# A change to a kernel

A Trainium2 kernel in raw Bass. Each change is traced through the code before it is run; then its result is given, and at the end why.

## The inputs

From the reference program:

~~~python
D_MODEL = 1024
BATCH = 1
SEQ = 256
DEPTH = 1
RET_HEADS = 8
RET_DK = 64
RET_DV = 128
RET_CHUNK = 128
DIFF_HEADS = 8
DIFF_DK = 64
DIFF_DV = 2 * DIFF_DK
Q_BLOCK = 128
EPS = 1e-6
RET_QK = RET_HEADS * RET_DK
RET_V = RET_HEADS * RET_DV
DIFF_QK = DIFF_HEADS * 2 * DIFF_DK
DIFF_V = DIFF_HEADS * DIFF_DV
IN_SPLITS = (RET_QK, RET_QK, RET_V, RET_V, DIFF_QK, DIFF_QK, DIFF_V, DIFF_V, D_MODEL, D_MODEL)
N_IN = 2 * RET_QK + 2 * RET_V + 2 * DIFF_QK + 2 * DIFF_V + 2 * D_MODEL
DEPTH_2 = 2
N_A = DEPTH_2 // 2
N_B = DEPTH_2 - N_A
N_HEADS = 16
HEAD_DIM = D_MODEL // N_HEADS
D_FF = 2816
CONV_WIDTH = 31
RMS_EPS = 1e-6
LN_EPS = 1e-5
HALF_STEP = 0.5
_drawn_inputs = setup_inputs
def setup_inputs(seed=0):
    out = dict(first_inputs(seed))
    for name, value in second_inputs(seed + 1).items():
        if name != "x":
            out[name + "_2"] = value
    return out
def setup_inputs(seed=0):
    import zlib
    import numpy as np
    out = dict(_drawn_inputs(seed))
    spreads = {}
    factors = {'ret_norm_g': 8.0,
     'diff_q_norm_g': 8.0,
     'diff_k_norm_g': 8.0,
     'diff_lq1': 200.0,
     'diff_lk1': 46.352,
     'diff_lq2': 8.0,
     'diff_lk2': 8.0,
     'diff_sub_norm_g': 8.0,
     'ffn1_norm_2': 5.305,
     'mix_norm_2': 4.666,
     'ffn2_norm_2': 6.256,
     'conv_b_pw1_2': 32.222,
     'conv_b_dw_2': 22.959,
     'conv_ln_g_2': 19.764,
     'conv_ln_b_2': 39.9,
     'conv_b_pw2_2': 28.198,
     'kv_norm_2': 18.5,
     'final_norm_2': 25.778}
    for name, (base, spread) in spreads.items():
        noise = np.random.default_rng([zlib.crc32(name.encode()), seed]).standard_normal(out[name].shape)
        drawn = base * np.exp(spread * noise) if base else spread * noise
        out[name] = __import__('jax').numpy.asarray(drawn.astype(out[name].dtype))
    for name, factor in factors.items():
        out[name] = (out[name] * factor).astype(out[name].dtype)
    return out
~~~

## The kernel

This version passes the check below. Parts that the changes do not touch are left out, as marked.

~~~python
import math
from contextlib import ExitStack
import numpy as np
import concourse.bass as bass
from concourse import mybir
F32 = mybir.dt.float32
F32R = mybir.dt.float32r
ACT = mybir.ActivationFunctionType
ALU = mybir.AluOpType
AX = mybir.AxisListType
P = 128
T = 256
TT = T // P
D = 1024
KT = D // P
CW = 512
SLOTS = 4
AHEAD = 2
SLAB_K = 4
F = 2816
FW = CW // 2
# ... lines 22 to 36 left out
QR, KR, VR, QD, KD, VD, GR, MR, GD, MD, WR, WD, WO = 0, 1, 2, 4, 6, 8, 10, 12, 14, 16, 18, 20, 22
W_IN_COLS = ([0, 512, 1024, 1536] + [3072, 3584, 4096, 4608, 5120, 5632] + [2048, 2560]
# ... lines 39 to 53 left out
PLACE, SLABS = places()
HIST = TAPS - 1
WINDOW = P + HIST
SPEC_A = P
SPEC_B = 3 * (WINDOW // 2 - 1) + 2 - SPEC_A
SPEC_COLS = 2 * P
# ... lines 60 to 68 left out
    for r, (k, part) in enumerate(spec):
# ... lines 70 to 76 left out
        half, row = divmod(r, P)
# ... lines 78 to 82 left out
GROW = {n: i * KT for i, n in enumerate(GAINS)}
NG = len(GAINS) * KT
# ... lines 85 to 92 left out
def build(nc, A, out):
    with ExitStack() as ctx:
        def sb(name, shape, dt=F32, to=ctx):
            return to.enter_context(nc.sbuf_tensor(name, shape, dt))
        def sem(name):
            return ctx.enter_context(nc.semaphore(name))
        raw = sb("raw", [P, SLOTS, SLAB_K * CW])
        whi = sb("whi", [P, SLOTS, SLAB_K * CW], F32R)
        wlo = sb("wlo", [P, SLOTS, SLAB_K * CW], F32R)
        h = sb("h", [P, TT, D])
        aT = sb("aT", [P, KT, 2, T], F32R)
        aT_hi, aT_lo = aT[:, :, 0, :], aT[:, :, 1, :]
        ident = sb("ident", [P, P])
        gain = sb("gain", [P, NG])
# ... lines 107 to 132 left out
        gain_rows = attw[:, 0:P]
# ... lines 134 to 186 left out
        own_tokens = table[:, 0:SPEC_COLS]
        last_tokens = table[:, SPEC_COLS:2 * SPEC_COLS]
# ... lines 189 to 202 left out
        acc_pair = [ctx.enter_context(nc.psum_tensor(f"acc{p}", [P, TT, CW], F32)) for p in range(2)]
        acc = [[pair[:, t, :] for t in range(TT)] for pair in acc_pair]
        tp_pair = ctx.enter_context(nc.psum_tensor("tp", [P, 2, CW], F32))
        tp = [tp_pair[:, i, :] for i in range(2)]
        att_pair = ctx.enter_context(nc.psum_tensor("att", [P, 2, CW], F32))
        att = [att_pair[:, i, :] for i in range(2)]
        spair = [att_pair, acc_pair[1], tp_pair]
        landed = [sem(f"slab_landed{i}") for i in range(SLOTS)]
        hi_ready = sem("hi_ready")
        lo_ready = sem("lo_ready")
        half_done = sem("half_done")
# ... lines 214 to 219 left out
        tp_ready = sem("tp_ready")
        tp_hi = sem("tp_hi")
        tp_lo = sem("tp_lo")
        norm_g_landed = sem("norm_g_landed")
# ... lines 224 to 230 stand in the diff
        gout_landed = sem("gout_landed")
        pool_ready = sem("pool_ready")
        gain_t = sem("gain_transposed")
        gain_ready = sem("gain_ready")
# ... lines 235 to 255 left out
        fwd_mm = sem("tokens_analysed"); prod_done = sem("spectra_multiplied"); inv_mm = sem("tokens_made_again")
# ... lines 257 to 280 left out
        p1, p2a, pkv, pq, po = PLACE["pw1"], PLACE["pw2"], PLACE["kv"], PLACE["q"], PLACE["o"]
# ... lines 282 to 293 left out
        def _(sp_):
            def x_half(n, landed_):
                cols = slice(n * CW, (n + 1) * CW)
                for t in range(TT):
                    sp_.dma_start(h[:, t, cols], A["x"][0, t * P:(t + 1) * P, cols]).then_inc(landed_, 16)
            x_half(0, x_left)
            def load(k, top, bottom, halves=2):
                if k >= SLOTS:
                    sp_.wait_ge(lo_ready, k - SLOTS + 1)
# ... lines 303 to 309 stand in the diff
                for s, (col, half) in enumerate(order):
                    cols = slice(col, col + CW)
                    load(k0 + s, rows(w, 4 * half, 2, cols), rows(w, 4 * half + 2, 2, cols))
            def gated_pair(k, wg, wu, col, half):
                load(k, rows(wg, 4 * half, 4, col), rows(wu, 4 * half, 4, col), halves=1)
            def ffn(name, wg, wu, wd):
                k0 = PLACE[name].k
                for s, (c, half) in enumerate(pair_order(FC)):
                    gated_pair(k0 + s, wg, wu, slice(c * FW, (c + 1) * FW), half)
                for s in range(DOWN_SLABS):
                    parts = []
                    for q in (2 * s, 2 * s + 1):
                        n, pair = divmod(q, FT // 2)
                        parts.append(rows(wd, 2 * pair, 2, slice(n * CW, (n + 1) * CW)))
# ... lines 324 to 332 stand in the diff
            square(2 * WO, A["w_out"][0], [(c * CW, half) for c, half in order2])
            def ffn_named(name, which, layer):
                ffn(name, A[f"{which}_w_gate_2"][layer], A[f"{which}_w_up_2"][layer], A[f"{which}_w_down_2"][layer])
            ffn_named("ffn1a", "ffn1", 0)
            pw1 = A["conv_w_pw1_2"][0]
            for s, (c, half) in enumerate(pair_order(4)):
                load(p1.k + s, rows(pw1, 4 * half, 4, slice(c * FW, (c + 1) * FW)),
                     rows(pw1, 4 * half, 4, slice(D + c * FW, D + (c + 1) * FW)), halves=1)
# ... lines 341 to 347 left out
            for t in range(TT):
                sp_.wait_ge(out_left, t + 1)
                sp_.wait_ge(out_ready, t + 1)
                sp_.dma_start(out[0, t * P:(t + 1) * P, :], h[:, t, :]).then_inc(out_landed, 16)
            sp_.wait_ge(out_landed, 16 * TT)
        @block.gpsimd
        def _(pool):
# ... lines 355 to 367 left out
            def rsqrt(dst, src, tmp, scale, eps, done):
# ... lines 369 to 372 left out
                nc.gpsimd.tensor_tensor(dst, tmp, e, ALU.pow).then_inc(done, 1)
# ... lines 374 to 397 left out
            for c in range(4):
# ... lines 399 to 401 left out
                if c == 3:
# ... lines 403 to 406 left out
                    for t in range(TT):
                        nc.gpsimd.tensor_scalar(c_r[:, t, :], c_r[:, t, :], rs_half[:, t:t + 1], None,
                                                ALU.mult).then_inc(cr_ready, 1)
# ... lines 410 to 414 left out
            for i in range(DH):
# ... lines 416 to 419 left out
                nc.gpsimd.tensor_scalar(headbias[:, i % 2, :], rel[:, :], 2.0 ** (-8.0 * (i + 1) / DH), None,
                                        ALU.mult).then_inc(db_ready, 1)
# ... lines 422 to 425 left out
            for t in range(TT):
                nc.gpsimd.tensor_scalar(c_d[:, t, :], c_d[:, t, :], rs_half[:, t:t + 1], 1.0 - LAM_INIT,
                                        ALU.mult, ALU.mult).then_inc(cd_ready, 1)
            pool.wait_ge(tp_ready, 16)
# ... lines 430 to 433 left out
            pool.wait_ge(half_done, 2 * p1.k)
            pool.dma_start(pbias[:, :, 0:FW], A["conv_b_pw1_2"][0:1, 0:D].rearrange("a (c n) -> a c n", n=FW)
                           .to_broadcast([P, 4, FW])).then_inc(conv_dma, 16)
            pool.dma_start(pbias[:, :, FW:CW], A["conv_b_pw1_2"][0:1, D:2 * D].rearrange("a (c n) -> a c n", n=FW)
                           .to_broadcast([P, 4, FW])).then_inc(conv_dma, 16)
# ... lines 439 to 443 left out
            for t in range(TT):
                pool.dma_start(spec[SPEC_B:SPEC_B + 1, 1, t, :], A["conv_b_dw_2"][0:1, :]).then_inc(taps_landed, 16)
# ... lines 446 to 453 left out
            pool.wait_ge(half_done, 2 * pq.k)
# ... lines 455 to 468 left out
            residual_rs(RS_F2B)
            pool.dma_start(g_out[:, :], A["final_norm_2"].rearrange("(a n) -> a n", a=1)
                           .to_broadcast([P, D])).then_inc(gout_landed, 16)
        @block.tensor
        def _(pe):
            mm_ = nc.tensor.matmul
            def natural(Tx, kt, t):
                return Tx[:, kt, t * P:(t + 1) * P]
            def part(banks, Th, Tl, slot, pos, kts, t, first_, last_, tokens=natural, split=None):
                for j, kt in enumerate(kts):
                    if split and t == 0:
                        pe.wait_ge(*split(kt))
                    cols = slice((pos + j) * CW, (pos + j + 1) * CW)
                    hi_, lo_ = whi[:, slot, cols], wlo[:, slot, cols]
                    mm_(banks[t][:, :], tokens(Th, kt, t), hi_, start=first_ and j == 0, stop=False)
                    mm_(banks[t][:, :], tokens(Tl, kt, t), hi_, start=False, stop=False)
                    last = mm_(banks[t][:, :], tokens(Th, kt, t), lo_, start=False,
                               stop=last_ and j == len(kts) - 1)
                return last
            def slab(k, g, half, Th, Tl, tokens=natural, split=None):
                if half == 0 and g >= 2:
                    pe.wait_ge(acc_free, 2 * (g - 1))
                pe.wait_ge(lo_ready, k + 1)
                for t in range(TT):
                    part(acc[g % 2], Th, Tl, k % SLOTS, 0, range(4 * half, 4 * half + 4), t,
                         half == 0, half == 1, tokens, split).then_inc(half_done, 1)
            def turned_slab(k, g, half, tiles=range(CW // P)):
                if half == 0:
                    pe.wait_ge(acc_free, 2 * (g - 1))
                pe.wait_ge(lo_ready, k + 1)
                slot = k % SLOTS
                for f in tiles:
                    bank, n = divmod(f, FW // P)
                    dst = acc[g % 2][bank][:, n * T:(n + 1) * T]
# ... lines 503 to 511 left out
                    if n == 1:
                        last.then_inc(half_done, 1)
            def wide_slab(k, name, c, half):
                w = PLACE[name]
                pe.wait_ge(lo_ready, k + 1)
                slot = k % SLOTS
                for up in range(2):
# ... lines 519 to 531 left out
                    last.then_inc(half_done, 1)
# ... lines 533 to 540 left out
            def fill(b, src, kts):
                if b >= 2:
                    pe.wait_ge(tp_lo, b - 1)
                for q, kt in enumerate(kts):
                    for t in range(TT):
                        last = nc.tensor.transpose(tp[b % 2][:, q * T + t * P:q * T + (t + 1) * P],
                                                   src(kt, t), ident[:, :])
                last.then_inc(tp_ready, 1)
            def of(buf):
                return lambda kt, t: buf[:, t, kt * P:(kt + 1) * P]
# ... lines 551 to 564 left out
            def ffn_pe(name):
# ... lines 566 to 568 left out
                for s, (c, half) in enumerate(pair_order(FC)):
                    if s == 1:
                        exit_fills(w.b - 2, w.g - 1, 1)
                    pe.wait_ge(tp_lo, w.b - 2 if s < 2 else w.b)
# ... lines 573 to 582 left out
                for s in range(DOWN_SLABS):
                    k = w.k + 2 * FC + s
                    g = w.g + FC + (2 * s) // FC
                    pe.wait_ge(lo_ready, k + 1)
                    n0, q0 = divmod(2 * s, FC)
                    n1, q1 = divmod(2 * s + 1, FC)
                    if n0 == n1:
# ... lines 590 to 592 left out
                        for t in range(TT):
# ... lines 594 to 596 left out
                            part(acc[g % 2], hT_hi, hT_lo, k % SLOTS, 0, range(2 * q0, 2 * q0 + 4), t,
                                 q0 == 0, q1 == FC - 1).then_inc(half_done, 1)
                    else:
# ... lines 600 to 603 left out
                        last.then_inc(half_done, 1)
                        pe.wait_ge(acc_free, 2 * g)
                        for t in range(TT):
                            last = part(acc[(g + 1) % 2], hT_hi, hT_lo, k % SLOTS, 2, range(0, 2), t, True, False)
                        last.then_inc(half_done, 1)
                    if s == 6 and name != "ffn2b":
                        if name in SPREADS:
# ... lines 611 to 622 stand in the diff
            stay_busy(8)
            def ret_scores(m):
                parts = [slice(RDK * e, RDK * (e + 1)) for e in range(2)]
                for e, pr in enumerate(parts):
                    mm_(att[e][:, 0:T], qkT_r[pr, 4 + m, 0:P], qkT_r[pr, m, :], start=True, stop=True)
                for e, pr in enumerate(parts):
                    mm_(att[e][:, T:3 * P], qkT_r[pr, 4 + m, P:T], qkT_r[pr, m, P:T], start=False, stop=True,
                        skip_group_check=True).then_inc(r_score, 1)
            first_order = pair_order(18) + [(c, half) for c in range(18, 24) for half in range(2)]
# ... lines 632 to 652 stand in the diff
                slab(s, c, half, Th, Tl, split=split)
                if s == GAIN_STEP:
                    pe.wait_ge(gains_landed, 16 * (len(GAINS) - 1))
                    pe.wait_ge(tp_lo, 4)
                    nc.tensor.transpose(tp[0][:, 0:NG], gain_rows[0:NG, :], ident[0:NG, 0:NG]).then_inc(gain_t, 1)
# ... lines 658 to 669 left out
                if RET0 < s <= RET0 + RH:
# ... lines 671 to 680 left out
                    mm_(tp[i % 2][:, P:T], pr[:, T:3 * P], v[:, 1, :], start=False, stop=True).then_inc(r_out, 1)
# ... lines 682 to 688 left out
                if DTR0 <= s < DTR0 + 4:
                    for e in range(2):
# ... lines 691 to 696 left out
                        src = rowbuf if i < 4 else rowbuf2
# ... lines 698 to 703 left out
                if DIF0 <= s < DIF0 + DH:
# ... lines 705 to 709 left out
                    for j in range(2):
# ... lines 711 to 713 left out
                        mm_(att[j][:, P:3 * P], qh[:, P:T], kh[:, :], start=True, stop=True).then_inc(d_score, 1)
# ... lines 715 to 725 left out
                if DIF0 + 1 < s <= DIF0 + DH + 1:
# ... lines 727 to 735 left out
                    mm_(tp[1][:, P:T], w3[:, T:3 * P], v[:, 1, :], start=False, stop=True).then_inc(d_out, 1)
# ... lines 737 to 757 left out
            def analyse_taps():
                pe.wait_ge(taps_landed, 16 * 7)
                for half, rows_ in ((0, SPEC_A), (1, SPEC_B)):
                    for q in range(4):
                        at = slice(32 * q, 32 * q + TAPS)
                        last = mm_([att, tp][q // 2][q % 2][0:rows_, half * T:(half + 1) * T],
                                   of_taps[at, half * P:half * P + rows_], taps[at, :], start=True, stop=True)
                last.then_inc(tap_mm, 1)
            def analyse(c):
                pe.wait_ge(glu_done, 2 * c + 2)
                if c < 2:
                    pe.wait_ge(tap_done, 4)
                else:
# ... lines 771 to 787 stand in the diff
                pe.wait_ge(normed, 2 * t + n + 1)
                if t == 1:
                    pe.wait_ge(siluc, 4 * n + 4)
                for j in range(4):
                    kt = 4 * n + j
                    last = nc.tensor.transpose(tp[n][:, j * P:(j + 1) * P], yn[:, t, kt * P:(kt + 1) * P], ident[:, :])
                last.then_inc(yn_tr, 1)
            def pw2_part(t, c, half, kts):
                k = p2a.k + 2 * half + c
                for kt in kts:
                    pe.wait_ge(silo, KT * t + kt + 1)
# ... lines 799 to 801 left out
            for s, (c, half) in enumerate(pair_order(4)):
                if s == 1:
                    exit_fills(p1.b - 2, p1.g - 1, 1)
                pe.wait_ge(tp_lo, p1.b - 2 if s < 2 else p1.b)
                slab(p1.k + s, p1.g + c, half, aT_hi, aT_lo)
                if s == 2:
                    analyse_taps()
                if s in (4, 5):
# ... lines 810 to 822 stand in the diff
                    for c in range(2):
                        if kt == 4 * half:
                            pe.wait_ge(lo_ready, p2a.k + 2 * half + c + 1)
                        last = pw2_part(0, c, half, (kt,))
                        if kt == KT - 1:
# ... lines 828 to 831 left out
            pw2_part(1, 0, 0, range(0, 4)).then_inc(half_done, 2)
            pw2_part(1, 0, 1, range(4, 8)).then_inc(pw2_left, 1)
            pw2_part(1, 1, 0, range(0, 4)).then_inc(half_done, 4)
            exit_fills(p2a.b, p2a.g, 0)
            pw2_part(1, 1, 1, range(4, 8)).then_inc(half_done, 2)
            ffn_pe("ffn2a")
            for s, (c, half) in enumerate(KV_ORDER):
                if s == 1:
                    exit_fills(pkv.b - 2, pkv.g - 1, 1)
                pe.wait_ge(tp_lo, pkv.b - 2 if s < 2 else pkv.b)
# ... lines 842 to 851 left out
            pe.wait_ge(tp_lo, pq.b - 2)
# ... lines 853 to 855 left out
            pe.wait_ge(tp_lo, pq.b)
# ... lines 857 to 895 left out
            def out_part(k, banks, half, t, split=None):
                pe.wait_ge(lo_ready, k + 1)
                part(banks, aT_hi, aT_lo, k % SLOTS, 0, range(4 * half, 4 * half + 4), t,
                     half == 0, half == 1, split=split).then_inc(half_done, 1)
# ... lines 900 to 926 left out
        @block.scalar
        def _(act):
            A_ = nc.scalar.activation
            def cast(k, late=0):
# ... lines 931 to 937 stand in the diff
            def done(k, t):
                act.wait_ge(half_done, 2 * k + t + 1)
            def fill_hi(b, dst, kts, g=None):
                act.wait_ge(tp_ready, b + 1)
                if g is None:
                    A_(dst, tp[b % 2][:, :].rearrange("p (k n) -> p k n", n=T), ACT.Copy).then_inc(tp_hi, 1)
                    return
                for q, kt in enumerate(kts):
                    last = A_(dst[:, kt, :], tp[b % 2][:, q * T:(q + 1) * T], ACT.Copy,
                              scale=gain[:, GROW[g] + kt:GROW[g] + kt + 1])
                last.then_inc(tp_hi, 1)
            def exit_hi(b, half, g):
                for q in range(2):
                    kt = 4 * half + 2 * q
                    fill_hi(b + q, aT_hi, (kt, kt + 1), g)
# ... lines 953 to 968 stand in the diff
                        for t in range(TT):
                            done(2 * c + 1, t)
                            if 2 * (c - QD) + t > 0:
                                act.wait_ge(qk_ss, 2 * (c - QD) + t)
                            A_(squares[:, :], acc[c % 2][t][:, :], ACT.Square, scale=rs[:, RS_X, t:t + 1])\
# ... lines 974 to 986 left out
                if RET0 <= s < RET0 + RH:
# ... lines 988 to 992 left out
                    A_(headbias[:, i % 2, :], rel[:, :], ACT.Exp, scale=LOG_GAMMA[i]).then_inc(rb_ready, 1)
# ... lines 994 to 1001 left out
                if DTR0 < s <= DTR0 + 4:
                    for e in range(2):
                        i = 2 * (s - DTR0 - 1) + e
                        act.wait_ge(dt_fill, i + 1)
                        A_(qkT_d[:, 2 * i:2 * i + 2, :], att[i % 2][:, :].rearrange("p (k n) -> p k n", n=T), ACT.Copy,
                           scale=dqk_s[:, i // 4:i // 4 + 1]).then_inc(dt_done, 1)
                if DIF0 + 1 < s <= DIF0 + DH + 1:
# ... lines 1009 to 1012 left out
                    A_(attT[:, i % 2, :], tp[0][:, 0:3 * P], ACT.Copy).then_inc(d_trc, 1)
# ... lines 1014 to 1018 left out
                if ODT < s <= ODT + 2:
                    for e in range(2):
                        q = 2 * (s - ODT - 1) + e
                        fill_hi(8 + q, aT_hi, (2 * q, 2 * q + 1), "diff_sub_norm_g")
                if s in (2 * WO - 1, 2 * WO + 1):
                    n = (s - 2 * WO + 1) // 2
                    for q in range(2):
                        kt = 4 * n + 2 * q
# ... lines 1027 to 1036 stand in the diff
                if DIF0 < s <= DIF0 + DH:
                    i = s - DIF0 - 1
                    act.wait_ge(d_max, i + 1)
                    for j in range(2):
                        for q in range(2):
                            cols = slice(0, P) if q == 0 else slice(P, 3 * P)
                            n = 2 * j + q
                            last = A_(prob[:, j, cols], prob[:, j, cols], ACT.Exp,
# ... lines 1045 to 1054 left out
            def ffn_act(name, use, gain_in, gain_out):
# ... lines 1056 to 1063 left out
                def silu(c):
                    act.wait_ge(gate_ready, before + c + 1)
                    A_(act_out[:, c % 2, :, :], act_out[:, c % 2, :, :], ACT.Silu).then_inc(silu_made, 1)
                def hidden(c):
                    act.wait_ge(hid_ready, before + c + 1)
                    A_(hT_hi[:, 2 * c:2 * c + 2, :], hid[:, c % 2, :, :], ACT.Copy).then_inc(hid_hi, 1)
# ... lines 1070 to 1094 left out
            def glu_sigmoid(c):
                for t in range(TT):
                    act.wait_ge(acc_free, 2 * (p1.g + c) + t + 1)
                    A_(pre[:, c % 2, t, FW:CW], pre[:, c % 2, t, FW:CW], ACT.Sigmoid).then_inc(glu_sig, 1)
            for s in range(8):
# ... lines 1100 to 1103 left out
                if s == 3:
                    act.wait_ge(tap_mm, 1)
                    for half, rows_ in ((0, SPEC_A), (1, SPEC_B)):
                        for q, pair in enumerate((att_pair, tp_pair)):
                            A_(tap_spec[0:rows_, half, q * CW:(q + 1) * CW].rearrange("p (b n) -> p b n", n=T),
                               pair[0:rows_, :, half * T:(half + 1) * T], ACT.Copy).then_inc(tap_done, 1)
# ... lines 1110 to 1116 left out
            A_(ydev[:, 0:1], ymv[:, 0, 1:2], ACT.Sqrt, bias=ln_eps[:, 0:1]).then_inc(dev_ready, 1)
            nc.scalar.preload_act_table_set("silu_and_others")
            def conv_silu(t, kt):
                act.wait_ge(yn_tr, 2 * t + kt // 4 + 1)
                g_, b_ = GROW["ln_g"] + kt, GROW["ln_b"] + kt
                A_(yT[:, kt, t * P:(t + 1) * P], tp[kt // 4][:, (kt % 4) * P:(kt % 4 + 1) * P], ACT.Silu,
                   scale=gain[:, g_:g_ + 1], bias=gain[:, b_:b_ + 1]).then_inc(siluc, 1)
            def conv_high(t, kt):
                act.wait_ge(siluc, KT * t + kt + 1)
                cols = slice(t * P, (t + 1) * P)
                A_(aT_hi[:, kt, cols], yT[:, kt, cols], ACT.Copy).then_inc(silh, 1)
# ... lines 1128 to 1150 left out
            def stick_out_hi(j):
                act.wait_ge(s_pv, j + 1)
                A_(aT_hi[:, j, :], acc[0][j % 2][:, 0:T], ACT.Copy).then_inc(s_hi, 1)
            for i in range(SH // 2 + 3):
                if i < SH // 2:
                    e = sp_raw[:, i % SP, :, :]
                    act.wait_ge(s_min, i + 1)
                    A_(e, e, ACT.Exp).then_inc(act_step, 1)
                    act.wait_ge(act_step, i + 1)
                    A_(e, e, ACT.Ln, bias=1.0).then_inc(s_ln, 1)
                if 2 <= i < SH // 2 + 2:
                    n = i - 2
                    act.wait_ge(s_arg, n + 1)
                    A_(wexp[:, n % SP, :, :], wexp[:, n % SP, :, :], ACT.Exp).then_inc(s_exp, 1)
# ... lines 1165 to 1180 left out
            def deviation(t, i, n):
                act.wait_ge(sum_ready, t + 1)
                act.wait_ge(last_sq, n)
                A_(last_std[:, t:t + 1], last_ss[:, t, i:i + 1], ACT.Sqrt, bias=last_sum[:, t:t + 1]).then_inc(last_dev, 1)
            def left_out(t):
                act.wait_ge(last_rs, t + 1)
                A_(h[:, t, 0:CW], h[:, t, 0:CW], ACT.Copy, scale=last_scale[:, t:t + 1]).then_inc(out_left, 1)
# ... lines 1188 to 1202 left out
        def _(dve):
# ... lines 1204 to 1210 left out
            def low(k):
                if k >= SLABS:
                    return
                slot = k % SLOTS
                dve.wait_ge(hi_ready, k + 1)
                V.tensor_tensor(wlo[:, slot, :], raw[:, slot, :], whi[:, slot, :].bitcast(F32), ALU.subtract)\
                    .then_inc(lo_ready, 1)
            def done(k, t):
                dve.wait_ge(half_done, 2 * k + t + 1)
            def fill_lo(b, hi_, lo_, kts, g=None):
                dve.wait_ge(tp_hi, b + 1)
                if g is None:
                    V.tensor_tensor(lo_, tp[b % 2][:, :].rearrange("p (k n) -> p k n", n=T), hi_.bitcast(F32),
                                    ALU.subtract).then_inc(tp_lo, 1)
                    return
                for q, kt in enumerate(kts):
                    last = V.scalar_tensor_tensor(lo_[:, kt, :], tp[b % 2][:, q * T:(q + 1) * T],
                                                  gain[:, GROW[g] + kt:GROW[g] + kt + 1],
                                                  hi_[:, kt, :].bitcast(F32), ALU.mult, ALU.subtract)
                last.then_inc(tp_lo, 1)
# ... lines 1231 to 1254 left out
            def out_scaled(dst, g, k, scale):
                for t in range(TT):
                    done(k, t)
                    V.tensor_scalar(dst(t), acc[g % 2][t][:, :], scale[:, t:t + 1], None, ALU.mult)\
                        .then_inc(acc_free, 1)
# ... lines 1260 to 1275 stand in the diff
            for s in range(2 * FIRST_CHUNKS):
                if s == 3:
                    dve.wait_ge(rs_ready, 1)
                for c in (0, 1, 2, 3, 8, 9):
                    if s == (c + 3 if c < 2 else 2 * c + 2):
                        dst = {0: qk_r, 1: qk_r, 2: v_r, 3: v_r, 8: qk_r, 9: qk_r}[c]
                        out_scaled(lambda t: dst[:, t, (c % 2) * CW:(c % 2 + 1) * CW], c,
# ... lines 1283 to 1289 left out
                for c in range(GR, GR + 8):
                    if s == 2 * c + 2:
                        cols = slice((c % 2) * CW, (c % 2 + 1) * CW)
                        for t in range(TT):
                            dve.wait_ge(act_read, act_base[c] + t + 1)
                            if c in (MR, MR + 1, MD, MD + 1):
                                sig = sig_r if c < GD else sig_d
# ... lines 1297 to 1301 left out
                            dst = gated if c < MR else v_r[:, t, cols]
# ... lines 1303 to 1312 left out
                if RET0 < s <= RET0 + RH:
# ... lines 1314 to 1320 left out
                    V.scalar_tensor_tensor(attT[:, i % 2, T:3 * P], att[i % 2][:, T:3 * P], RDK ** -0.5,
                                           headbias[:, i % 2, 0:P], ALU.mult, ALU.mult).then_inc(r_prob, 1)
                if DIF0 < s <= DIF0 + DH:
# ... lines 1324 to 1336 left out
                    V.tensor_scalar(nmx[:, i % 2, :], mx[:, i % 2, :], -1.0, None, ALU.mult).then_inc(d_max, 1)
# ... lines 1338 to 1351 left out
                for c in range(WR, WR + 4):
                    if s == 2 * c + 2:
                        cols = slice((c % 2) * CW, (c % 2 + 1) * CW)
                        for t in range(TT):
# ... lines 1356 to 1359 left out
                            else:
                                step(V.tensor_tensor(gated, acc[c % 2][t][:, :], sig_d[:, t, cols], ALU.mult))
                                sync()
                                V.tensor_tensor(h[:, t, cols], gated, h[:, t, cols], ALU.add).then_inc(acc_free, 1)
                                dve.wait_ge(acc_free, 2 * c + t + 1)
                if s == 2 * WO + 2:
                    dve.wait_ge(x_again, 16 * TT)
# ... lines 1367 to 1376 stand in the diff
                if s == LAM_STEP:
                    dve.wait_ge(small_landed, 16 * 8)
                    step(V.tensor_scalar(dqk_s[:, 0:1], dqk_g[:, 0:1], DDK ** -0.5, None, ALU.mult))
                    step(V.tensor_copy(dqk_s[:, 1:2], dqk_g[:, 1:2]))
                    for i in range(2):
                        sync()
                        step(V.tensor_tensor_reduce(lprod[:, :], lvec[:, 2 * i, :], lvec[:, 2 * i + 1, :], 1.0, 0.0,
                                                    ALU.mult, ALU.add, lsum[:, i:i + 1]))
# ... lines 1385 to 1390 left out
                if s == GAIN_STEP + 1:
                    dve.wait_ge(gain_t, 2)
                    V.tensor_copy(gain[:, KT:NG], tp[0][:, KT:NG]).then_inc(gain_ready, 1)
                for c in range(QD, QD + 4):
                    if s == 2 * c + 2:
                        dst = rowbuf if c < KD else rowbuf2
                        for t in range(TT):
                            dve.wait_ge(qk_rs, 2 * (c - QD) + t + 1)
                            V.scalar_tensor_tensor(heads8(dst[:, t, (c % 2) * CW:(c % 2 + 1) * CW]),
                                                   heads8(acc[c % 2][t][:, :]), rs[:, RS_X, t:t + 1],
                                                   r_qk[:, t, c - QD, :].unsqueeze(2).to_broadcast([P, 8, DDK]),
                                                   ALU.mult, ALU.mult).then_inc(acc_free, 1)
# ... lines 1403 to 1446 left out
            def ffn_dve(name, use, gain_in, gain_out, enter):
# ... lines 1448 to 1451 left out
                def summed(c):
                    k = w.k + 2 * c + 1 if c else w.k + 2
                    gate, up = act_out[:, c % 2, :, :], hid[:, c % 2, :, :]
                    dve.wait_ge(lo_ready, k + AHEAD + 1)
                    if c:
# ... lines 1457 to 1460 left out
                        V.tensor_tensor(gate, gate, spread, ALU.mult).then_inc(gate_ready, 1)
# ... lines 1462 to 1464 left out
                    else:
                        done(k, 1)
                        one = [acc[w.g % 2][bank].rearrange("p (f n) -> p f n", n=T) for bank in range(2)]
                        V.tensor_tensor(gate, one[0], spread, ALU.mult).then_inc(gate_ready, 1)
# ... lines 1469 to 1475 left out
                def hidden(c):
                    dve.wait_ge(hid_hi, before + c + 1)
                    tiles = slice(2 * c, 2 * c + 2)
                    V.tensor_tensor(hT_lo[:, tiles, :], hid[:, c % 2, :, :], hT_hi[:, tiles, :].bitcast(F32),
                                    ALU.subtract).then_inc(hid_lo, 1)
# ... lines 1481 to 1504 left out
                for s in range(1, DOWN_SLABS):
                    if s == 6:
                        dve.wait_ge(rs_down_ready, use + 1)
                        residual(w.g + FC, 0, rs_down[:, use, :],
                                 lambda t: dve.wait_ge(half_done, 2 * (w.k + 2 * FC + 5) + 1),
# ... lines 1510 to 1528 left out
            def glu(c):
                for t in range(TT):
                    dve.wait_ge(glu_sig, 2 * c + t + 1)
                    V.tensor_tensor(u[:, t, c * FW:(c + 1) * FW], pre[:, c % 2, t, 0:FW], pre[:, c % 2, t, FW:CW],
                                    ALU.mult).then_inc(glu_done, 1)
            def multiply(c):
# ... lines 1535 to 1538 left out
                for half, rows_ in ((0, SPEC_A), (1, SPEC_B)):
                    V.tensor_tensor(spec[0:rows_, half, :, cols],
                                    [att, tp][c % 2][half][0:rows_, :].rearrange("p (t n) -> p t n", n=FW),
                                    tap_spec[0:rows_, half, cols].unsqueeze(1).to_broadcast([rows_, TT, FW]),
                                    ALU.mult).then_inc(prod_done, 1)
# ... lines 1544 to 1575 left out
            def normalise(t, n):
                V.tensor_scalar(yn[:, t, n * CW:(n + 1) * CW], y_banks(t)[n][:, :], ymv[:, t, 0:1], yrs[:, t:t + 1],
                                ALU.subtract, ALU.mult).then_inc(normed, 1)
            def conv_low(t, kt):
                dve.wait_ge(silh, KT * t + kt + 1)
                cols = slice(t * P, (t + 1) * P)
                V.tensor_tensor(aT_lo[:, kt, cols], yT[:, kt, cols], aT_hi[:, kt, cols].bitcast(F32), ALU.subtract)\
                    .then_inc(silo, 1)
            conv_stats(0, 0)
            conv_stats(0, 1)
            conv_variance(0)
            dve.wait_ge(dev_ready, 1)
            step(V.reciprocal(yrs[:, 0:1], ydev[:, 0:1]))
            sync()
# ... lines 1590 to 1603 stand in the diff
                conv_low(1, kt)
            def pw2_residual(t, n):
                cols = h[:, t, n * CW:(n + 1) * CW]
                return V.tensor_tensor(cols, pw2_banks[t][n][:, :], cols, ALU.add)
# ... lines 1608 to 1610 left out
            dve.wait_ge(acc_free, 2 * p2a.g + 1)
# ... lines 1612 to 1616 left out
            dve.wait_ge(acc_free, 2 * p2a.g + 2)
# ... lines 1618 to 1620 left out
            def leave_pw2():
                done(p2a.k + 3, 1)
                pw2_residual(1, 1).then_inc(acc_free, 2)
                dve.wait_ge(acc_free, 2 * p2a.g + 4)
# ... lines 1625 to 1647 left out
            for s in range(4):
# ... lines 1649 to 1654 left out
                if s == 3:
                    rs_rows("q", att[0])
                    turned_out(qT[:, 0:4, :], pq.g, lambda bank: dve.wait_ge(half_done, 2 * pq.k + 4 + bank),
# ... lines 1658 to 1706 left out
            def last_residual(t, cols, from_):
                to = h[:, t, cols]
                V.scalar_tensor_tensor(to, from_[:, cols.start - CW:cols.stop - CW], rs_down[:, RS_F2B, t:t + 1], to,
                                       ALU.mult, ALU.add).then_inc(last_res, 1)
# ... lines 1711 to 1715 left out
            for t in range(TT):
                dve.wait_ge(last_sq, t + 1)
                V.tensor_tensor(h[:, t, 0:CW], h[:, t, 0:CW], g_out[:, 0:CW], ALU.mult).then_inc(left_by_g, 1)
# ... lines 1719 to 1757 left out
~~~

## The check

Each version is built for the chip and then run in the instruction-level simulator with its race detector on. The run must end, and the outputs must be finite and agree with the reference within bounds. A version can fail by a data race, a semaphore race, a deadlock, NaN or inf, wrong values, a read of memory that it has not written, or a refusal by the build. The simulator fills memory that was never written with NaN and refuses most reads of bytes that still belong to an earlier tile.

## Change 1, to the kernel above

~~~diff
--- before.py
+++ after.py
@@ -224,7 +224,9 @@
         gains_landed = sem("other_gains_landed")
         small_landed = sem("small_vectors_landed")
         x_left = sem("x_left_landed"); x_right = sem("x_right_landed")
-        top_landed = sem("first_top_landed"); top_hi = sem("first_top_high"); top_lo = sem("first_top_low")
+        tops_landed = [sem(f"slab{i}_top_landed") for i in range(3)]
+        part_hi = [sem(f"slab{i}_part_high") for i in range(3)]; part_lo = [sem(f"slab{i}_part_low") for i in range(3)]
+        turned_hi = sem("first_turned_high"); turned_lo = sem("first_turned_low")
         x_again = sem("x_again")
         conv_dma = sem("conv_dma")
         taps_landed = sem("taps_landed")
@@ -303,7 +305,7 @@
                 for q, src in enumerate((top, bottom)):
                     dst = raw[:, k % SLOTS, :].rearrange("p (k n) -> p k n", n=CW)
                     dst = dst[:, 2 * q:2 * q + 2, :] if halves == 2 else dst[:, :, q * FW:(q + 1) * FW]
-                    sp_.dma_start(dst, src).then_inc(top_landed if (k, q) == (0, 0) else landed[k % SLOTS], 16)
+                    sp_.dma_start(dst, src).then_inc(tops_landed[k] if k < 3 and q == 0 else landed[k % SLOTS], 16)
             def rows(w, kt, nkt, col, width=CW):
                 return w[kt * P:(kt + nkt) * P, col].rearrange("(k p) n -> p k n", p=P)
             def square(k0, w, order):
@@ -324,9 +326,9 @@
                     load(k0 + 2 * FC + s, *parts)
             w_in = A["w_in"][0]
             start = pair_order(18)
-            square(0, w_in, [(W_IN_COLS[c], half) for c, half in start[:1]])
+            square(0, w_in, [(W_IN_COLS[c], half) for c, half in start[:2]])
             x_half(1, x_right)
-            square(1, w_in, [(W_IN_COLS[c], half) for c, half in start[1:]])
+            square(2, w_in, [(W_IN_COLS[c], half) for c, half in start[2:]])
             order2 = plain_order(2)
             square(2 * WR, A["ret_w_o"][0], [(c * CW, half) for c, half in order2])
             square(2 * WD, A["diff_w_o"][0], [(c * CW, half) for c, half in order2])
@@ -611,12 +613,13 @@
                             pe.wait_ge(rsb_ready, SPREADS.index(name) + 1)
                         exit_fills(w.b, w.g + FC, 0)
             pe.wait_ge(pool_ready, 1)
-            pe.wait_ge(norm_g_landed, 16)
-            nc.tensor.transpose(att[0][:, 0:KT], gain_rows[0:KT, :], ident[0:KT, 0:KT]).then_inc(gain_t, 1)
             def stay_busy(n):
                 for _ in range(n):
                     mm_(att[1][:, 0:P], ident[:, :], ident[:, :], start=True, stop=True)
-            stay_busy(4)
+            stay_busy(3)
+            pe.wait_ge(norm_g_landed, 16)
+            nc.tensor.transpose(att[0][:, 0:KT], gain_rows[0:KT, :], ident[0:KT, 0:KT]).then_inc(gain_t, 1)
+            stay_busy(5)
             pe.wait_ge(x_left, 32)
             for b in range(2):
                 fill(b, of(h), (2 * b, 2 * b + 1))
@@ -632,21 +635,33 @@
             for s, (c, half) in enumerate(first_order):
                 Th, Tl = (aT_hi, aT_lo) if c < WR or WD <= c < WO else (bT_hi, bT_lo)
                 if s == 0:
-                    pe.wait_ge(tp_lo, 1)
-                    for kt in range(2):
-                        pe.wait_ge(top_lo, kt + 1)
+                    for kt in range(SLAB_K):
+                        pe.wait_ge(*((tp_lo, kt // 2 + 1) if kt % 2 else (turned_lo, kt // 2 + 1)))
+                        if kt < SLAB_K - 1:
+                            pe.wait_ge(part_lo[0], kt + 1)
+                        else:
+                            pe.wait_ge(lo_ready, 1)
                         for t in range(TT):
-                            part(acc[0], aT_hi, aT_lo, 0, kt, (kt,), t, kt == 0, False)
-                    pe.wait_ge(tp_lo, 2)
-                    pe.wait_ge(lo_ready, 1)
+                            last = part(acc[0], aT_hi, aT_lo, 0, kt, (kt,), t, kt == 0, False)
+                    last.then_inc(half_done, 2)
+                    continue
+                if s in (1, 2):
+                    pe.wait_ge(part_lo[s], 1)
+                    if s == 2:
+                        pe.wait_ge(tp_lo, 3)
                     for t in range(TT):
-                        part(acc[0], aT_hi, aT_lo, 0, 2, (2, 3), t, False, False).then_inc(half_done, 1)
-                    pe.wait_ge(x_right, 32)
-                    for b in range(2, 4):
-                        fill(b, of(h), (2 * b, 2 * b + 1))
+                        part(acc[c % 2], aT_hi, aT_lo, s, 0, range(4 * half, 4 * half + 2), t, half == 0, False)
+                    if s == 1:
+                        pe.wait_ge(x_right, 32)
+                        for b in range(2, 4):
+                            fill(b, of(h), (2 * b, 2 * b + 1))
+                    pe.wait_ge(lo_ready, s + 1)
+                    if s == 2:
+                        pe.wait_ge(tp_lo, 4)
+                    for t in range(TT):
+                        part(acc[c % 2], aT_hi, aT_lo, s, 2, range(4 * half + 2, 4 * half + 4), t, False, half == 1)\
+                            .then_inc(half_done, 1)
                     continue
-                if s == 2:
-                    pe.wait_ge(tp_lo, 4)
                 split = None
                 if c in (WR, WD, WO):
                     split = lambda kt: (tp_lo, {WR: 4, WD: 8, WO: 12}[c] + kt // 2 + 1)
@@ -771,17 +786,17 @@
                     pe.wait_ge(prod_done, 2 * (c - 1))
                 banks = [att, tp][c % 2]
                 cols = slice(c * FW, (c + 1) * FW)
-                halo = slice(P - 32, P)
-                for half, rows_ in ((0, SPEC_A), (1, SPEC_B)):
-                    to = slice(half * P, half * P + rows_)
-                    mm_(banks[half][0:rows_, 0:FW], own_tokens[:, to], u[:, 0, cols], start=True, stop=True)
-                    mm_(banks[half][0:rows_, FW:CW], own_tokens[:, to], u[:, 1, cols], start=True, stop=False)
-                    last = mm_(banks[half][0:rows_, FW:CW], last_tokens[halo, to], u[halo, 0, cols],
-                               start=False, stop=True)
+                for half in range(2):
+                    to = slice(half * P, (half + 1) * P)
+                    mm_(banks[half][:, 0:FW], own_tokens[:, to], u[:, 0, cols], start=True, stop=True)
+                    mm_(banks[half][:, FW:CW], own_tokens[:, to], u[:, 1, cols], start=True, stop=False)
+                    last = mm_(banks[half][:, FW:CW], last_tokens[:, to], u[:, 0, cols], start=False, stop=True)
                 last.then_inc(fwd_mm, 1)
-            def make_tokens(t, n):
+            def make_tokens(t, n, between=None):
                 cols = slice(n * CW, (n + 1) * CW)
                 mm_(y_banks(t)[n][:, :], back[:, 0:P], spec[:, 0, t, cols], start=True, stop=False)
+                if between:
+                    between()
                 mm_(y_banks(t)[n][:, :], back[0:SPEC_B + 1, P:2 * P], spec[0:SPEC_B + 1, 1, t, cols],
                     start=False, stop=True).then_inc(inv_mm, 1)
             def transpose_y(t, n):
@@ -810,13 +825,13 @@
                     analyse(s - 4)
             analyse(2)
             analyse(3)
-            pe.wait_ge(prod_done, 8)
+            pe.wait_ge(prod_done, 4)
             pe.wait_ge(acc_free, 2 * (p1.g + 3) + 2)
             make_tokens(0, 0)
+            pe.wait_ge(prod_done, 8)
             make_tokens(0, 1)
             make_tokens(1, 0)
-            transpose_y(0, 0)
-            make_tokens(1, 1)
+            make_tokens(1, 1, lambda: transpose_y(0, 0))
             transpose_y(0, 1)
             for half in range(2):
                 for kt in range(4 * half, 4 * half + 4):
@@ -931,7 +946,7 @@
                 if k >= SLABS:
                     return
                 slot = k % SLOTS
-                act.wait_ge(landed[slot], 32 * (k // SLOTS + 1) - (16 if slot == 0 else 0))
+                act.wait_ge(landed[slot], 32 * (k // SLOTS + 1) - (16 if slot < 3 else 0))
                 if k >= SLOTS:
                     act.wait_ge(half_done, 2 * (k - SLOTS + 1) + late)
                 A_(whi[:, slot, :], raw[:, slot, :], ACT.Copy).then_inc(hi_ready, 1)
@@ -953,16 +968,27 @@
             act.dma_start(gain_rows[0:KT, :], A["norm_g"][0].rearrange("(k p) -> k p", p=P)).then_inc(norm_g_landed, 16)
             nc.scalar.preload_act_table_set("exp_and_others")
             act.wait_ge(gain_ready, 1)
-            for b in range(2):
-                fill_hi(b, aT_hi, (2 * b, 2 * b + 1), "norm_g")
-            bottom = slice(2 * CW, SLAB_K * CW)
-            act.wait_ge(top_landed, 16)
-            for kt in range(2):
-                cols = slice(kt * CW, (kt + 1) * CW)
-                A_(whi[:, 0, cols], raw[:, 0, cols], ACT.Copy).then_inc(top_hi, 1)
-            act.wait_ge(landed[0], 16)
-            A_(whi[:, 0, bottom], raw[:, 0, bottom], ACT.Copy).then_inc(hi_ready, 1)
-            cast(1)
+            def first_hi(kt):
+                act.wait_ge(tp_ready, kt // 2 + 1)
+                A_(aT_hi[:, kt, :], tp[kt // 2 % 2][:, kt % 2 * T:(kt % 2 + 1) * T], ACT.Copy,
+                   scale=gain[:, kt:kt + 1]).then_inc(tp_hi if kt % 2 else turned_hi, 1)
+            def cast_part(k, kts):
+                cols = slice(kts.start * CW, kts.stop * CW)
+                if kts.start < 2:
+                    act.wait_ge(tops_landed[k], 16)
+                else:
+                    act.wait_ge(landed[k], 16)
+                A_(whi[:, k, cols], raw[:, k, cols], ACT.Copy).then_inc(hi_ready if kts.stop == SLAB_K else part_hi[k], 1)
+            first_hi(0)
+            cast_part(0, range(0, 1))
+            first_hi(1)
+            cast_part(0, range(1, 2))
+            first_hi(2)
+            first_hi(3)
+            cast_part(0, range(2, 3))
+            cast_part(0, range(3, 4))
+            cast_part(1, range(0, 2))
+            cast_part(1, range(2, 4))
             for s in range(2 * FIRST_CHUNKS):
                 for c in range(QD, QD + 4):
                     if s == 2 * c + 2:
@@ -1027,10 +1053,13 @@
                         fill_hi(12 + 2 * n + q, bT_hi[:, kt:kt + 2, :], None)
                 if s == 2 * FIRST_CHUNKS - 1:
                     exit_hi(16, 0, "ffn1a")
-                cast(s + AHEAD)
                 if s == 0:
-                    for b in range(2, 4):
-                        fill_hi(b, aT_hi, (2 * b, 2 * b + 1), "norm_g")
+                    cast_part(2, range(0, 2))
+                    fill_hi(2, aT_hi, (4, 5), "norm_g")
+                    cast_part(2, range(2, 4))
+                    fill_hi(3, aT_hi, (6, 7), "norm_g")
+                else:
+                    cast(s + AHEAD)
                 if s == LAM_STEP:
                     act.wait_ge(lsum_ready, 1)
                     A_(lexp[:, :], lpair[:, :], ACT.Exp).then_inc(lexp_ready, 1)
@@ -1260,16 +1289,31 @@
             dve.wait_ge(gain_t, 1)
             V.tensor_copy(gain[:, 0:KT], att[0][:, 0:KT]).then_inc(gain_ready, 1)
             dve.wait_ge(gain_ready, 1)
-            for b in range(2):
-                fill_lo(b, aT_hi, aT_lo, (2 * b, 2 * b + 1), "norm_g")
-            for part_, made, count, sig in ((slice(0, CW), top_hi, 1, top_lo), (slice(CW, 2 * CW), top_hi, 2, top_lo),
-                                            (slice(2 * CW, SLAB_K * CW), hi_ready, 1, lo_ready)):
-                dve.wait_ge(made, count)
-                V.tensor_tensor(wlo[:, 0, part_], raw[:, 0, part_], whi[:, 0, part_].bitcast(F32), ALU.subtract)\
-                    .then_inc(sig, 1)
+            def first_lo(kt):
+                dve.wait_ge(*((tp_hi, kt // 2 + 1) if kt % 2 else (turned_hi, kt // 2 + 1)))
+                V.scalar_tensor_tensor(aT_lo[:, kt, :], tp[kt // 2 % 2][:, kt % 2 * T:(kt % 2 + 1) * T], gain[:, kt:kt + 1],
+                                       aT_hi[:, kt, :].bitcast(F32), ALU.mult, ALU.subtract)\
+                    .then_inc(tp_lo if kt % 2 else turned_lo, 1)
+            def low_of_part(k, kts, n):
+                cols = slice(kts.start * CW, kts.stop * CW)
+                if kts.stop == SLAB_K:
+                    dve.wait_ge(hi_ready, k + 1)
+                else:
+                    dve.wait_ge(part_hi[k], n)
+                V.tensor_tensor(wlo[:, k, cols], raw[:, k, cols], whi[:, k, cols].bitcast(F32), ALU.subtract)\
+                    .then_inc(lo_ready if kts.stop == SLAB_K else part_lo[k], 1)
+            first_lo(0)
+            low_of_part(0, range(0, 1), 1)
+            first_lo(1)
+            low_of_part(0, range(1, 2), 2)
+            first_lo(2)
+            first_lo(3)
+            low_of_part(0, range(2, 3), 3)
+            low_of_part(0, range(3, 4), 4)
             for t in range(TT):
                 stats_half(t, 0)
-            low(1)
+            low_of_part(1, range(0, 2), 1)
+            low_of_part(1, range(2, 4), 2)
             def heads8(v):
                 return v.rearrange("p (g d) -> p g d", d=DDK)
             sig_r, sig_d = rowbuf2, qkT_r[:, :, :].rearrange("p (t a) n -> p t (a n)", t=TT)
@@ -1367,10 +1411,14 @@
                     residual(WO, 0, 1.0, lambda t: done(2 * WO + 1, t))
                 if s == 2 * FIRST_CHUNKS - 1:
                     exit_lo(16, 0, "ffn1a")
-                low(s + AHEAD)
                 if s == 0:
-                    for b in range(2, 4):
-                        fill_lo(b, aT_hi, aT_lo, (2 * b, 2 * b + 1), "norm_g")
+                    low_of_part(2, range(0, 2), 1)
+                    fill_lo(2, aT_hi, aT_lo, (4, 5), "norm_g")
+                    low_of_part(2, range(2, 4), 2)
+                    fill_lo(3, aT_hi, aT_lo, (6, 7), "norm_g")
+                else:
+                    low(s + AHEAD)
+                if s == 0:
                     for t in range(TT):
                         stats_half(t, 1)
                     stats_close(RS_X)
@@ -1590,14 +1638,15 @@
             normalise(0, 0)
             normalise(0, 1)
             conv_stats(1, 0)
-            for kt in range(4):
-                conv_low(0, kt)
+            conv_low(0, 0)
             conv_stats(1, 1)
             conv_variance(1)
-            low(p2a.k + 3)
+            for kt in range(1, 4):
+                conv_low(0, kt)
             dve.wait_ge(yrs_ready, 1)
             normalise(1, 0)
             normalise(1, 1)
+            low(p2a.k + 3)
             for kt in range(4, KT):
                 conv_low(0, kt)
             for kt in range(KT):
~~~

### Trace

1. The hunks, in order.
- Semaphores: `top_landed`, `top_hi` and `top_lo` give way to `tops_landed[3]`, `part_hi[3]`, `part_lo[3]`, `turned_hi` and `turned_lo`.
- Loads: the top half of slabs 0, 1 and 2 increments its own semaphore. `x_right` is issued after slab 1.
- PE start: `stay_busy(4)` becomes 3 before and 5 after the gain transpose (banks att[0], att[1]).
- PE s = 0, 1, 2: finer waits, accumulating into acc[0] and acc[1], with fills 2 and 3 in the middle of s = 1.
- `analyse`: full 128 rows of `last_tokens` and `u`, and 128 output rows.
- `make_tokens`: a `between` hook and an earlier start at `prod_done` 4.
- ACT: `cast` threshold for slots 0 to 2; `first_hi` and `cast_part`.
- DVE: `first_lo` and `low_of_part`; `conv_low` and `low(p2a.k + 3)` move.

2. Do the load counts agree? For k = 0, 1, 2 the top gives `tops_landed[k]` 16 and the bottom gives `landed[k]` 16. At k = 4 slot 0 reaches 16 + 32 = 48, and `cast(4)` waits 32*2 - 16 = 48. Slot 3 waits 32 at k = 3. The last slab follows the same formula. `cast_part` waits the top for `kts.start < 2` and `landed[k]` 16 otherwise. The load of k = 4 into raw slot 0 waits `lo_ready` 1, which only `range(3, 4)` gives, after the other parts on the same DVE queue. That closes the raw slots.

3. Do `square(0, ... start[:2])` and `square(2, ... start[2:])` keep slab numbers? They give k = 0, 1, then 2 onward. `x_half(1)` only moves, and the PE still waits `x_right` 32 before reading that half.

4. PE start. `pool_ready` still precedes the first use of `ident`, and `norm_g_landed` precedes the transpose. DVE copies att[0] after `gain_t` 1 while `stay_busy(5)` writes att[1], a different bank. Closed.

5. PE s = 0 by hand. kt = 0: `turned_lo` 1, `part_lo[0]` 1. kt = 1: `tp_lo` 1, `part_lo[0]` 2. kt = 2: `turned_lo` 2, `part_lo[0]` 3. kt = 3: `tp_lo` 2, `lo_ready` 1. DVE gives `part_lo[0]` three times, then `lo_ready`. `half_done` rises by 2 at the last matmul, so the total of 2 stands; matmuls complete in program order per the Trainium skill's TensorE page.

6. s = 1 and 2. The old wait on `tp_lo` 4 at s = 2 and its use of the first tiles at s = 1 put half 0 at s = 1 and half 1 at s = 2. s = 1 uses kt 0 and 1, then 2 and 3 after `lo_ready` 2. s = 2 uses kt 4 and 5 after `tp_lo` 3, then 6 and 7 after `tp_lo` 4 and `lo_ready` 3. ACT issues slab 1's parts before its loop, then slab 2 top, fill 2, slab 2 bottom, fill 3; DVE mirrors this. No cycle appears. `continue` now also skips the later body for s = 1 and 2; it would drop work only if a step constant such as `GAIN_STEP` were 1 or 2, and its definition is left out.

7. Do fills 2 and 3 overwrite tp too early? `fill(2)` waits `tp_lo` 1, from `first_lo(1)`, after both DVE reads and, through `tp_hi` 1, both ACT reads of tp[0]. `fill(3)` waits `tp_lo` 2 likewise. PE against the readers is ordered.

8. Are the two readers of one tp bank ordered with each other? ACT: `tp[kt // 2 % 2][:, kt % 2 * T:(kt % 2 + 1) * T]`, so kt = 0 and 1 both read tp[0], and kt = 2 and 3 both read tp[1]. One tp bank is CW = 512 fp32, 2 KiB, exactly one PSUM bank, so both column halves are in the same bank on all partitions.

9. Run kt = 2 and 3. ACT issues `first_hi(2)`, incrementing `turned_hi` to 2, then at once `first_hi(3)`. The only wait of the latter is `tp_ready` 2, already met by `first_hi(2)`. DVE's `first_lo(2)` waits `turned_hi` 2 and reads tp[1][:, 0:256]. `first_hi(3)` reads tp[1][:, 256:512] at that time. No line makes `first_hi(3)` wait for `turned_lo` 2, nor `first_lo(2)` for `tp_hi` 2.

10. Did the removed code have this overlap? `fill_hi` with a gain increments `tp_hi` only after both kt reads of the bank, and `fill_lo` waits that count, so ACT had left the bank before DVE entered. The split into `turned_hi` and `tp_hi` takes that order away. The same holds at kt = 0 and 1, where `first_lo(0)` and `first_hi(1)` meet on tp[0]; only `cast_part(0, range(0, 1))` stands between on ACT, and it waits for the weights, not for DVE.

11. Does a pair of reads matter? The Trainium skill's PSUM page states that ScalarE and VectorE on one bank and quadrant at once raise `PSUM_COLLISION`, reads against reads and disjoint columns included. The suspicion stands as an unordered bank conflict. Whether the detector counts read against read is not printed.

12. `analyse`: SPEC_B = 3*78 + 2 - 128 = 108. The new output rows 108 to 127 are not read by `multiply`, which takes `0:rows_`. Rows 0 to 95 of `last_tokens` are newly read; lines that fill `table` are left out. Zeros there would leave the sums as before.

13. `make_tokens(0, 0)` reads spec columns 0 to 511, c = 0 and 1. `multiply` gives two increments each, so `prod_done` 4 covers it. `transpose_y(0, 0)` inside the open group writes tp[0], after `prod_done` 8; its `normed` 1 needs only the earlier token products. The second matmul then gives `inv_mm` 4, which `conv_stats(1, 1)` would follow. `y_banks` is left out.

14. DVE tail: `conv_variance(1)` comes earlier, and `low(p2a.k + 3)` later but before `conv_low(0, 4)`; PE wants that slab at half 1 only. No printed wait closes a cycle.

15. Weighing. Counts, slots and refill order hold. The earliest fault met is the shared-bank reading at the first turned tiles, tp[0] and then tp[1], with the kt = 2, 3 pair back to back. The unseen table and `GAIN_STEP` lines come later and show nothing wrong in print. The forecast is a data race by PSUM bank conflict, with doubt only over whether two reads are counted.

Verdict before the run: it fails with a data race (chance of passing: 41 in 100).

### Result

The version failed with a data race.

~~~text
PsumBankConflict: PSUM bank conflict (core 0): DVE READ(tp) and the earlier Activation READ(tp) both use PSUM bank 4, partitions 0-31, and nothing orders them: the earlier instruction is Activation instruction #4 and engine DVE is only synchronized with Activation instructions through #2.
Prior Instruction I-8230 : ACT Activation wait:S[tp_ready]>=1 out=[dt.float32r@aT_set+512:[[4096, 128], [1, 256]]] in=[dt.float32@tp_set+256:[[1024, 128], [1, 256]], 0, dt.float32@gain_set+1:[[96, 128], [1, 1]], 0] func=ActivationFunctionType.Copy  update:S[tp_hi]++1
Current Instruction I-9823 : DVE TensorScalarPtr wait:S[first_turned_high]>=1 out=[dt.float32r@aT_set+256:[[4096, 128], [1, 256]]] in=[dt.float32@tp_set:[[1024, 128], [1, 256]], dt.float32@gain_set:[[96, 128], [1, 1]], dt.float32@aT_set:[[4096, 128], [1, 256]]] op0=AluOpType.mult reverse0=False op1=AluOpType.subtract reverse1=False apply_transpose=False is_tensor_scalar_addr=False is_scalar_tensor_tensor=True is_tensor_tensor_scan=False negate_second_output=False  update:S[first_turned_low]++1
~~~

## Trying a fix

Step 10 of the trace found this fault. The earlier ACT read at `tp_set+256`, which raises `tp_hi`, is `first_hi(1)`; the current DVE read of `tp_set`, behind `first_turned_high` 1, is `first_lo(0)`. Odd `first_hi` calls need a wait on `turned_lo`, for both banks.

~~~diff
--- before.py
+++ after.py
@@ -971,4 +971,6 @@
             def first_hi(kt):
                 act.wait_ge(tp_ready, kt // 2 + 1)
+                if kt % 2:
+                    act.wait_ge(turned_lo, kt // 2 + 1)
                 A_(aT_hi[:, kt, :], tp[kt // 2 % 2][:, kt % 2 * T:(kt % 2 + 1) * T], ACT.Copy,
                    scale=gain[:, kt:kt + 1]).then_inc(tp_hi if kt % 2 else turned_hi, 1)
~~~

Both banks are now read alternately: ACT even tile, DVE even tile, ACT odd tile, DVE odd tile. DVE's even read needs only `turned_hi` and weight parts that ACT has already cast, so no cycle closes; `turned_lo` reaches 1 and 2 as waited. The split by tile stays. The remaining risk is a second fault hidden later, in the widened `analyse` rows, the `between` hook or the moved DVE tail, which rest on left-out lines. Chance of passing: 77 in 100.

The patched version passed the check.

The pass confirms that the wait on `turned_lo` orders the reads of both banks, without proving any untested hunk alone; the patched version was not run on a chip. The patch cures the fault and gives up ACT's odd read beside DVE's even one. Two claims are too strong. "DVE's even read needs only `turned_hi` and weight parts": `first_lo(2)` also follows `first_lo(1)`, which waits `tp_hi` 1. "Odd `first_hi` calls need a wait": even `first_lo` calls waiting for `tp_hi` would also do.

## Why change 1 failed

The deciding rule is in the Trainium skill's PSUM page: ScalarE and VectorE collide when they access one bank and quadrant at once, even when both read and their columns are disjoint. In the passing kernel one `tp_hi` count per bank, given after both ScalarE reads, protected these lines. The page reports mostly wrong data and status 1004 for such colliding reads, so a run on a chip in which these reads overlap in time can end that way (not run).

The trace in hindsight. Steps 8 to 10 decided it, and they hold: one bank, two readers, and no wait in either direction between the second ScalarE read and DVE's first read. The result settles step 11's doubt: the checker counts read against read. Steps 6, 12 and 13 rested on left-out lines (`GAIN_STEP`, `table`, `y_banks`); the patched version keeps those changes and passes, which settles them for the simulator.

To carry over. When a hand-over of one PSUM bank between ScalarE and VectorE is split into finer pieces with a semaphore per piece, check that pieces in the same bank stay ordered between the two engines, reads included.
